# A change to a kernel

A Trainium2 kernel in raw Bass. Each change is traced through the code before it is run; then its result is given, and at the end why.

## The inputs

From the reference program:

~~~python
D_MODEL = 1024
BATCH = 1
SEQ = 256
DEPTH = 2
DEC_BATCH = 8
DEC_SEQ = 4
PAST_LEN = 1024
PAGE_SIZE = 128
N_EVEN = (DEPTH + 1) // 2
N_ODD = DEPTH // 2
EPS = 1e-6
D_A = D_MODEL // 2
CONV_A_WIDTH = 31
GDN_HEADS = 4
GDN_DK = 128
GDN_DV = 128
GDN_CONV = 4
GDN_CHUNK = 64
QKV_W = GDN_HEADS * (2 * GDN_DK + GDN_DV)
IN_AB = 2 * D_A + QKV_W + GDN_HEADS * GDN_DV + 2 * GDN_HEADS
C_PATTERNS = ((128, 1), (512, 4), (2048, 16))
N_GROUPS = len(C_PATTERNS)
C_HEADS = 8
C_HD = D_MODEL // C_HEADS
ROT_DIM = C_HD // 4
ROPE_THETA = 500000.0
ATT_BLOCK = 128
IN_C = 3 * N_GROUPS * C_HEADS * C_HD
PEER_HEADS = 8
N_KEYS = 128
N_EXPERTS = N_KEYS * N_KEYS
PEER_TOPK = 16
PEER_DKEY = 128
PEER_HALF = PEER_DKEY // 2
PEER_BLOCK = 128
PLE_DIM = 256
kernel_name = 'hybrid_conv_delta_dilated_peer_decode_step'
~~~

The reference program's inputs, by name, type and shape:

~~~text
x_prompt: float32 [1, 256, 1024]
x_sample: float32 [8, 4, 1024]
state_conv_a: float32 [1, 8, 30, 512]
state_conv_qkv: float32 [1, 8, 3, 1536]
state_delta: float32 [1, 8, 4, 128, 128]
cache_kv_w128: float32 [1, 8, 128, 2, 8, 128]
cache_kv_w512: float32 [1, 8, 512, 2, 8, 128]
cache_kv_w2048: float32 [1, 8, 1024, 2, 8, 128]
p_prompt: float32 [2, 1, 256, 256]
p_sample: float32 [2, 8, 4, 256]
norm_mix: float32 [2, 1024]
norm_ffn: float32 [2, 1024]
norm_ple: float32 [2, 1024]
norm_final: float32 [1024]
w_in_ab: float32 [1, 1024, 3080]
conv_a_w: float32 [1, 31, 512]
conv_a_b: float32 [1, 512]
ln_a_g: float32 [1, 512]
ln_a_b: float32 [1, 512]
conv_qkv_w: float32 [1, 4, 1536]
a_log: float32 [1, 4]
dt_bias: float32 [1, 4]
gdn_norm_g: float32 [1, 128]
w_out_ab: float32 [1, 1024, 1024]
w_in_c: float32 [1, 1024, 9216]
w_out_c: float32 [1, 1024, 1024]
peer_wq: float32 [2, 1024, 1024]
peer_keys: float32 [2, 8, 2, 128, 64]
peer_u: float32 [2, 16384, 1024]
peer_v: float32 [2, 16384, 1024]
ple_gate: float32 [2, 1024, 1024]
ple_proj: float32 [2, 256, 1024]
~~~

## The kernel

This version passes the check below. Parts that the changes do not touch are left out, as marked.

~~~python
from contextlib import ExitStack
from itertools import chain
import numpy as np
import concourse.bass as bass
from concourse import mybir
F32 = mybir.dt.float32
U32 = mybir.dt.uint32
ALU = mybir.AluOpType
ACT = mybir.ActivationFunctionType
AX_X = mybir.AxisListType.X
D = 1024
KC = D // 128
SEQ, DEC_B, DEC_T = 256, 8, 4
PAST = 1024
NS = DEC_B * DEC_T
NTOK = SEQ + NS
TILES = ((0, 128), (128, 128), (256, NS))
DEPTH = 2
EPS = 1e-6
D_A = 512
CAW = 31
GH, GD = 4, 128
CQW = 4
QKV_W = 1536
IN_AB = 2 * D_A + QKV_W + GH * GD + 2 * GH
CHUNK = 64
PATTERNS = ((128, 1), (512, 4), (2048, 16))
NG, CH, HD = 3, 8, 128
# ... lines 29 to 97 left out
        for gi, (win, dil) in enumerate(PATTERNS):
# ... lines 99 to 112 left out
def first_norm_phase(nc, K, T, hT, ahead):
    x, xs, h, hs, ident = K["x"], K["xs"], K["h"], K["hs"], K["ident"]
    with ExitStack() as ctx:
        P = Phase(nc, ctx, "n0")
        gain, gain_s, four = P.sb("gain", [128, D]), P.sb("gain_s", [128, 256]), P.sb("four", [128, 128])
# ... lines 118 to 125 left out
        with nc.Block() as block:
            @block.sync
            def _(sp):
# ... lines 129 to 134 left out
                sp.dma_start(gain[:], broadcast_rows(T["norm_mix"][0:1, :], D)).then_inc(gain_in, 16)
# ... lines 136 to 139 left out
            def _(pool):
                pool.dma_start(four[:], T["c_four"]).then_inc(four_in, 16)
                pool.dma_start(ident[:], T["c_ident"]).then_inc(ident_in, 16)
            @block.vector
            def _(dve):
# ... lines 145 to 150 left out
                V.tensor_tensor_reduce(out=hs[:], in0=xs[:], in1=xs[:], scale=1.0, scalar=0.0, op0=ALU.mult,
                                       op1=ALU.add, accum_out=st[:, 2, 0:1]).then_inc(part_ready, 1)
# ... lines 153 to 182 left out
            def _(act):
                act.wait_ge(x_in[1], 16)
                nc.scalar.activation(h[:, 1, :], x[:, 1, :], ACT.Square, accum_out=st[:, 1, 0:1]).then_inc(square_done, 1)
                act.wait_ge(mean_ready, 1)
                nc.scalar.activation(st[:, :, 2:3], st[:, :, 1:2], ACT.Sqrt).then_inc(root_ready, 1)
                act.wait_ge(cols_ready, 1)
                nc.scalar.activation(hT[:, :, 0:128], pt[0][:].rearrange("q (k c) -> q k c", k=KC), ACT.Copy)
                act.wait_ge(cols_ready, 3)
                for half in range(2):
                    nc.scalar.activation(hT[:].rearrange("p (j e) n -> p e j n", e=2)[:, half, :, SEQ:],
                                         pt[2][:, half * 128:half * 128 + 128].rearrange("p (j n) -> p j n", j=4),
                                         ACT.Copy)
QC = [4, 5, 6, 7, 0, 1, 2, 3, 8, 9, 10, 11]
AB_COLUMNS = [4, 0, 5, 1, 6, 2, 7, 3] + [8 + n for n in QC] + [20, 21, 22, 23]
def conv_delta_phase(nc, K, T, wring, w_in, w_out_in, mixT, rolls):
    x, h, hT, ident = K["x"], K["h"], K["hT"], K["ident"]
    JOBS_A = [(kind, c) for c in range(4) for kind in ("gate", "value")]
# ... lines 200 to 205 stand in the diff
        def __init__(self, lanes):
            self.heads = [[next(lane), i, lane] for i, lane in enumerate(lanes)]
        def run(self, limit=None):
            while self.heads:
                first = min(self.heads, key=lambda e: e[:2])
                if limit is not None and first[0] >= limit:
                    return
                first[0] = next(first[2], None)
                if first[0] is None:
                    self.heads.remove(first)
    with ExitStack() as ctx:
        P = Phase(nc, ctx, "mix0")
        conv = P.sb("conv", [128, 12, NTOK])
# ... lines 219 to 221 left out
        sqr = early[:, 0:4 * NTOK].rearrange("p (h n) -> p h n", h=4)
        sq, hist = P.sb("sample_q", [128, 12, DEC_B, CQW - 1 + DEC_T]), P.sb("hist_q", [128, 12, DEC_B, CQW - 1])
        last_q, last_a = P.sb("last_q", [128, 12, 3 + DEC_B * 3]), P.sb("last_a", [128, 4, 30 + DEC_B * DEC_T])
        wq, wa = P.sb("taps_q", [128, 12, CQW]), P.sb("taps_a", [128, 4, 34])
# ... lines 226 to 228 left out
        ones, win, scale8, rs = (P.sb("ones", [128, 128]), P.sb("window", [128, 15]), P.sb("head_scale", [8, 1]),
                                 P.sb("roots", [8, NTOK]))
        mean = sig[:, 0, :]
        ca = mixT[:, 0:4, :]
        flat_h = h[:].rearrange("p a b -> p (a b)")
        tail_q, tail_a = flat_h[0:27, 0:1536], flat_h[0:62, 1536:2048]
        vm = flat_h[:, 2048:3072].rearrange("p (b n) -> p b n", b=DEC_B)
        cst, own = P.sb("masks", [128, 1280]), P.sb("owner", [128, DEC_B])
        wab = P.sb("w_ab", [128, KC, 8])
        gate_rows, gn = P.sb("gate_rows", [128, 2, 3, 4]), P.sb("norm_gain", [128, 1])
        S0 = P.sb("S_sample", [128, DEC_B, 4, 128])
        ab, gt = P.sb("ab", [128, 3, 8]), P.sb("g_tmp", [128, 3, 4])
# ... lines 241 to 253 left out
        kd, kd_s = P.sb("k_decay", [128, 2, 4, 128]), P.sb("k_decay_s", [128, 128])
        qe = P.sb("q_exp", [128, 2, 4, 128])
        qz, wz = P.sb("q_wide_s", [128, DEC_B, 4, 32]), P.sb("w_wide_s", [128, DEC_B, 4, 32])
        M = conv[:].rearrange("p c n -> p (c n)")[:, 0:1536].rearrange("p (m h n) -> p m h n", m=3, h=GH)
        S = P.sb("S", [128, 4, 4, 128])
        u_s, vs, os_ = P.sb("u_s", [128, 128]), P.sb("v_new_s", [128, 128]), P.sb("o_s", [128, 128])
        og = conv[:].rearrange("p c n -> p (c n)")[:, 1536:1536 + 4 * NTOK].rearrange("p (h n) -> p h n", h=GH)
        banks = P.ps("banks", [128, 4096])
        bank = [banks[:, i * 512:(i + 1) * 512] for i in range(8)]
        heads = [b.rearrange("q (h c) -> q h c", h=4) for b in bank]
        low = [b[:, 0:256].rearrange("q (h c) -> q h c", h=4) for b in bank]
        high = [b[:, 256:512].rearrange("q (h c) -> q h c", h=4) for b in bank]
# ... lines 266 to 273 left out
        dve_steps, act_steps, pool_steps, stored = (P.sem(n) for n in ("dve_steps", "act_steps", "pool_steps", "stored"))
# ... lines 275 to 278 left out
        padded, last_q_ready, tail_q_ready, tail_q_out, last_a_ready, tail_a_ready, tail_a_out = (
            P.sem(n) for n in ("padded", "last_q_ready", "tail_q_ready", "tail_q_out", "last_a_ready", "tail_a_ready",
                               "tail_a_out"))
        samples_done, moved = P.sem("samples_done"), P.sem("moved")
        sig_done, glu_done, gate_done, ca_ready, mean_ready, centred, spare_ready, var_ready, ln_args, ln_root, ya_ready, ya_done = (
            P.sem(n) for n in ("sig_done", "glu_done", "gate_done", "ca_ready", "mean_ready", "centred", "spare_ready",
# ... lines 285 to 290 left out
        p_ready, p_copied, xx_ready, xx_done, k_rows, rk_done, v_rows, rv_done, solved, uw_done = (
            per_tile(n) for n in ("p_ready", "p_copied", "xx_ready", "xx_done", "k_rows", "rk_done", "v_rows", "rv_done",
                                  "solved", "uw_done"))
        cleared, qz_done, wS_ready, vs_done, os_ready, os_copied, oT_ready, vm_done, s_update, s_added = (
            P.sem(n) for n in ("cleared", "qz_done", "wS_ready", "vs_done", "os_ready", "os_copied", "oT_ready",
                               "vm_done", "s_update", "s_added"))
        state_ready, state_out, m_ready, m_done, q_ready, q_done = (
            P.sem(n) for n in ("state_ready", "state_out", "m_ready", "m_done", "q_ready", "q_done"))
        o_part, o_ready, sqr_done, sqr_s_done, og_done, og_s_done = (
            P.sem(n) for n in ("o_part", "o_ready", "sqr_done", "sqr_s_done", "og_done", "og_s_done"))
        osum_ready, oargs_done, oroot_done, orecip_done, owide_ready = (
            P.sem(n) for n in ("osum_ready", "oargs_done", "oroot_done", "orecip_done", "owide_ready"))
        acc_of = lambda j: bank[6 + j % 2][:, 0:NTOK]
        wpiece = wring[:].rearrange("p c k n -> p (c k n)").rearrange("p (s k n) -> p s k n", s=4, k=KC)
        spare = lambda c: (sig if c < 2 else sqs)[:, c % 2, :]
        half = lambda c: slice(c * CHUNK, (c + 1) * CHUNK)
        chunk_of = lambda n: (n // 2, half(n % 2))
        by_sample = lambda ap: ap.rearrange("p (h b t) -> p h b t", h=GH, b=DEC_B)
        PART = (slice(0, 128), slice(128, NTOK))
# ... lines 310 to 313 left out
        with nc.Block() as block:
            @block.sync
            def _(sp):
# ... lines 317 to 328 left out
                sp.dma_start(win[:], T["c_window"]).then_inc(delta_in, 16)
                sp.dma_start(scale8[:], T["c_head_scale"]).then_inc(delta_in, 16)
                sp.dma_start(gn[:], T["gdn_norm_g"].rearrange("a n -> n a")).then_inc(delta_in, 16)
                sp.dma_start(wa[:], T["taps_a"]).then_inc(a_in, 16)
# ... lines 333 to 335 left out
                for s in range(4, 12):
                    sp.wait_ge(col_ready, 2 * (s - 3))
                    sp.dma_start(wpiece[:, s % 4], T["w_ab"][:, s]).then_inc(w_in[s % 4], 16)
                    if s == 9:
                        sp.dma_start(S0[:].rearrange("p b h n -> p (b h n)"), T["state_rows"]).then_inc(state_in, 16)
                    roll(1)
# ... lines 342 to 348 stand in the diff
                def column(j):
                    s = j // 2
                    if j % 2 == 0:
                        pe.wait_ge(w_in[s % 4], 16 * (s // 4 + 1))
                    if j >= 2:
                        kind, c = JOBS_A[j - 2]
                        pe.wait_ge({"gate": sig_done, "value": glu_done, "qkv": z_ready, "out": gate_done}[kind], c + 1)
# ... lines 356 to 380 left out
                def tile(t):
# ... lines 382 to 400 left out
                    last.then_inc(k_rows[t], 1)
                    for lev in range(6):
                        if lev == 2:
# ... lines 404 to 408 left out
                            last.then_inc(v_rows[t], 1)
# ... lines 410 to 443 left out
                def samples():
# ... lines 445 to 457 left out
                    mm(a[:, 0:128], Lm_s[:, 0, :], ident[:], start=True, stop=True).then_inc(p_ready[2], 1)
# ... lines 459 to 464 left out
                    last.then_inc(k_rows[2], 1)
# ... lines 466 to 479 left out
                    for bb in range(DEC_B):
                        for hd in range(GH):
                            last = mm(b[32 * hd:32 * hd + 32, 128:256], wz[:, bb, hd, :], S0[:, bb, hd, :],
                                      start=(bb == 0), stop=(bb == DEC_B - 1))
                    last.then_inc(wS_ready, 1)
                    yield 22.3
                    pe.wait_ge(vs_done, 1)
                    pe.wait_ge(qz_done, 1)
                    for bb in range(DEC_B):
# ... lines 489 to 512 stand in the diff
                            key += 0.5
# ... lines 514 to 547 stand in the diff
                        last = mm(heads[to][:, hd, :], kd[r, t, hd, :], R[r, t, hd, 0, :], start=(hd == 0),
                                  stop=(n == 0 and hd == GH - 1))
                    return last
                def move(n, to):
                    t, r = chunk_of(n)
                    for hd in range(GH):
                        last = mm(heads[to][:, hd, :], R[r, t, hd, 1, :], kd[r, t, hd, :], start=True, stop=True)
                    last.then_inc(m_ready, 1)
                def carry(n, to):
                    for hd in range(GH):
                        last = mm(heads[to][:, hd, :], M[:, n - 1, hd, :], S[:, n - 1, hd, :], start=False, stop=(hd == GH - 1))
                    last.then_inc(state_ready, 1)
                def query_part(n, dst):
                    t, r = chunk_of(n)
                    for hd in range(GH):
                        last = mm(dst[:, hd, :], R[r, t, hd, 1, :], inT[r, t, hd, :], start=True, stop=True)
                    return last
                def intra(n, dst, first, final):
                    t, r = chunk_of(n)
                    for hd in range(GH):
                        last = mm(dst[:, hd, :], R[r, t, hd, 0, :], inT[r, t, hd, :], start=(first and hd == 0),
                                  stop=(final and hd == GH - 1))
                    return last
                def inter(n, dst):
                    t, r = chunk_of(n)
                    for hd in range(GH):
                        mm(dst[:, hd, :], S[:, n - 1, hd, :], qe[:, t, hd, r], start=False, stop=False)
                def main():
                    yield CHAIN + 1
                    pe.wait_ge(uw_done[0], 2)
                    gain(0, 0).then_inc(state_ready, 1)
                    move(1, 1)
# ... lines 580 to 626 stand in the diff
                    for hd in range(GH):
                        last = mm(heads[1][:, hd, :], over(ident[0:8, hd], 1, 128), rs[:, 0:128], start=True, stop=True)
                    last.then_inc(owide_ready, 1)
                    yield CHAIN + 10
                    pe.wait_ge(orecip_done, 2)
                    pe.wait_ge(og_done, 2)
                    pe.wait_ge(state_out, 4)
                    for hd in range(GH):
                        dst = bank[hd // 2 * 2][:, hd % 2 * 160:hd % 2 * 160 + 160]
                        last = mm(dst, over(ident[0:8, hd], 1, 128), rs[:, 128:NTOK], start=True, stop=True)
# ... lines 637 to 640 left out
                for t, (o, p) in enumerate(TILES[0:2]):
                    for k in range(KC):
                        mm(bank[0][0:p, t * 8:t * 8 + 8], hT[:, k, o:o + p], wab[:, k, :], start=(k == 0), stop=(k == KC - 1))
                for k in range(KC):
                    for hd in range(GH):
# ... lines 646 to 652 stand in the diff
                lanes.run(CROSS)
                for j in range(6, 11):
                    whole(j)
                for j in range(11, 19):
# ... lines 657 to 662 left out
                lanes.run()
            @block.scalar
            def _(act):
# ... lines 666 to 676 left out
                def silu(i):
                    act.wait_ge(conv_done, i + 1)
                    A(conv[:, QC[i], :], conv[:, QC[i], :], ACT.Silu).then_inc(silu_done, 1)
                    if i < 8:
# ... lines 681 to 683 left out
                        A(sqs[:, i % 2, :], conv[:, QC[i], :], ACT.Square).then_inc(square_done, 1)
# ... lines 685 to 699 left out
                def gate_out(c):
                    act.wait_ge(col_ready, FIRST_OUT + c + 1)
                    A(mixT[:, 4 + c, :], acc_of(FIRST_OUT + c), ACT.Silu).then_inc(gate_done, 1)
                def tile(t):
                    for lev in range(1, 6):
                        yield level_key(lev) + 0.5
                        act.wait_ge(p_ready[t], lev + 1)
                        A(P1[:, t], low[2 * t], ACT.Copy).then_inc(p_copied[t], 1)
                    yield CHAIN + 0.5
                    act.wait_ge(solved[t], 1)
                    A(R[:, t, 2:4], bank[2 * t + 1].rearrange("p (h s n) -> p h s n", h=2, s=2), ACT.Copy
                      ).then_inc(uw_done[t], 1)
                def gates():
                    for c, key in enumerate((10.2, 16.2, 20.2, 23.3)):
                        if c == 1:
                            yield 12.9
                            silu(11)
# ... lines 717 to 766 stand in the diff
                sigmoid(1)
                ch.step(A(gate_rows[:, 1], gate_rows[:, 1], ACT.Exp))
                ch(A(gt[:], gt[:], ACT.Exp, scale=-1.0))
                A(gt[:], gt[:], ACT.Ln, bias=1.0).then_inc(soft_ready, 1)
# ... lines 771 to 777 left out
                    take(i)
                    silu(i - 2)
                act.wait_ge(eps_done, 1)
                A(rs[:], rs[:], ACT.Sqrt).then_inc(root_done, 1)
# ... lines 782 to 788 stand in the diff
                ch = Chain(pool, pool_steps)
                G = nc.gpsimd
                G.memset(pq[:, :, 0:3], 0.0).then_inc(padded, 1)
                pool.wait_ge(q_in, 32)
# ... lines 793 to 795 left out
                for c in range(4):
# ... lines 797 to 799 left out
                    taps_of = over(over(wa[:, c, 0:CAW], 1, DEC_T), 1, DEC_B)
                    dst = ca[:, c, SEQ:]
# ... lines 802 to 808 left out
                    G.tensor_scalar(dst, dst, wa[:, c, 31:32], None, ALU.add).then_inc(samples_done, 1)
# ... lines 810 to 822 left out
                G.tensor_copy(last_q[:, :, 0:3], pq[:, :, SEQ:SEQ + 3]).then_inc(last_q_ready, 1)
                G.tensor_copy(last_q[:, :, 3:27].rearrange("p c (b t) -> p c b t", b=DEC_B),
                              sq[:, :, :, DEC_T:]).then_inc(last_q_ready, 1)
                pool.wait_ge(last_q_ready, 2)
# ... lines 827 to 833 left out
                pool.dma_start(wring[:, 1], T["w_out0"][:, 1]).then_inc(w_out_in[1], 16)
                pool.wait_ge(tail_q_out, 3)
                pool.dma_start(T["out_conv_qkv_p"][0, 0], tail_q[0:3, :]).then_inc(stored, 16)
                pool.dma_start(T["out_conv_qkv_s"][0], tail_q[3:27, :]).then_inc(stored, 16)
# ... lines 838 to 846 stand in the diff
            @block.vector
            def _(dve):
                ch = Chain(dve, dve_steps)
                V = nc.vector
                TT, TS, STT = V.tensor_tensor, V.tensor_scalar, V.scalar_tensor_tensor
                begin_at = (0, 19, 31, 36)
                taps = sorted(((c, k) for c in range(4) for k in range(CAW)), key=lambda e: (begin_at[e[0]] + e[1], e[0]))
                tapped = {}
                def tap(n=1):
                    for _ in range(n):
                        if not taps:
                            return
                        c, k = taps.pop(0)
# ... lines 860 to 908 left out
                def normalize(i):
                    dve.wait_ge(wide_ready, i + 1)
                    dve.wait_ge(silu_done, i + 1)
                    TT(conv[:, QC[i], :], conv[:, QC[i], :], bank[1 + i % 5][:, 0:NTOK], ALU.mult).then_inc(norm_done, 1)
                def tile(t):
# ... lines 914 to 925 left out
                    TT(gc[t][:, 3, :], gc[t][:, 1, :], gc[t][:, 0, :], ALU.subtract).then_inc(args_ready[t], 1)
# ... lines 927 to 932 left out
                    TT(inT[:, t], qk, dec[:, t, 0], ALU.mult).then_inc(l_ready[t], 1)
# ... lines 934 to 940 left out
                    TT(XX[:, t, 0], over(id64, 1, GH), low[2 * t], ALU.subtract).then_inc(xx_done[t], 1)
                    yield level_key(0) + 1
                    ch(TT(gc[t][:, 4, :], gc[t][:, 2, :], beta[:, t, :], ALU.mult))
                    dve.wait_ge(k_rows[t], 1)
                    ch.step(TT(R[:, t, :, 1, :], b, over(gc[t][:, 4, :], 2, 128), ALU.mult))
                    TT(kd[:, t], b, over(gc[t][:, 3, :], 2, 128), ALU.mult).then_inc(rk_done[t], 1)
                    for lev in range(1, 6):
# ... lines 948 to 950 left out
                        if lev < 5:
                            d = XX[:, t].rearrange("p s h n -> p (s h n)")
                            TT(d, d, a, ALU.subtract).then_inc(xx_done[t], 1)
                        else:
                            TT(XX[:, t, 0], XX[:, t, 0], low[2 * t], ALU.subtract).then_inc(xx_done[t], 1)
                        if lev == 2:
                            yield level_key(2) + 1.7
                            dve.wait_ge(v_rows[t], 1)
                            TT(R[:, t, :, 0, :], b, over(beta[:, t, :], 2, 128), ALU.mult).then_inc(rv_done[t], 1)
# ... lines 960 to 965 left out
                def samples():
# ... lines 967 to 973 left out
                    TT(gc[2][:, 3, :], gc[2][:, 1, :], gc[2][:, 0, :], ALU.subtract).then_inc(args_ready[2], 1)
# ... lines 975 to 983 left out
                    TT(XX_s[:, 1, :], ident[:], Lm_s[:, 0, :], ALU.subtract).then_inc(l_ready[2], 1)
# ... lines 985 to 987 left out
                    TT(XX_s[:, 0, :], ident[:], a[:, 0:128], ALU.subtract).then_inc(xx_done[2], 1)
                    yield 17.2
                    ch(TT(gc[2][:, 4, :], gc[2][:, 2, :], beta[:, 2, 0:1], ALU.mult))
                    dve.wait_ge(k_rows[2], 1)
                    ch.step(TS(R_s[:, 1, :], b[:, 0:128], gc[2][:, 4, 0:1], None, ALU.mult))
                    ch.step(TS(kd_s[:], b[:, 0:128], gc[2][:, 3, 0:1], None, ALU.mult))
                    TS(R_s[:, 0, :], b[:, 128:256], beta[:, 2, 0:1], None, ALU.mult).then_inc(rk_done[2], 1)
# ... lines 995 to 998 left out
                    TT(diagonal(qz), conv[:, 0:4, SEQ:].rearrange("p h (b t) -> p h b t", b=DEC_B), by_sample(eg_s[:]),
# ... lines 1000 to 1003 left out
                    TT(XX_s[:, 0, :], XX_s[:, 0, :], a[:, 0:128], ALU.subtract).then_inc(xx_done[2], 1)
                    yield 19.8
                    dve.wait_ge(solved[2], 1)
                    ch.step(V.tensor_copy(u_s[:], a[:, 0:128]))
                    V.tensor_copy(diagonal(wz), by_sample(b[:, 0:128])).then_inc(uw_done[2], 1)
                    yield 21.8
# ... lines 1010 to 1058 stand in the diff
                    ch.settle()
                    dve.sem_inc(ya_ready, 1)
                def carry(n, at):
                    t, r = chunk_of(n)
                    dve.wait_ge(m_ready, n)
                    for hd in range(GH):
                        last = STT(out=M[:, n - 1, hd, :], in0=ident[:], scalar=eg[:, t, hd, r.stop - 1:r.stop],
                                   in1=heads[at][:, hd, :], op0=ALU.mult, op1=ALU.subtract)
                    last.then_inc(m_done, 1)
                def main():
                    yield CHAIN + 1
                    dve.wait_ge(k_rows[2], 1)
                    dve.wait_ge(v_rows[0], 1)
                    dve.wait_ge(v_rows[1], 1)
                    ch.settle()
                    dve.wait_ge(qz_done, 1)
# ... lines 1075 to 1092 stand in the diff
                        view = lambda ap: ap[:, :, part * 128:part * 128 + 128].rearrange("p h (c n) -> p h c n", c=2)
                        for c in range(2):
                            cols = slice(part * 128 + c * CHUNK, part * 128 + (c + 1) * CHUNK)
                            last = STT(out=og[:, :, cols], in0=(low, high)[c][at], scalar=gn[:, 0:1],
                                       in1=mixT[:, 4:8, cols], op0=ALU.mult, op1=ALU.mult)
# ... lines 1098 to 1109 stand in the diff
                        yield CHAIN + 10.5 + part
                        dve.wait_ge(owide_ready, part + 1)
                        dve.wait_ge(og_done, part + 1)
                        if part:
                            dve.wait_ge(og_s_done, 1)
# ... lines 1115 to 1117 left out
                            ch.step(TT(pair(mixT[:, 4:8, PART[1]]), pair(og[:, :, PART[1]]), wide, ALU.mult))
                        else:
                            ch.step(TT(mixT[:, 4:8, PART[0]], og[:, :, PART[0]], heads[1], ALU.mult))
                ch.step(V.memset(ab[:], 0.0))
                ch.step(V.memset(ones[:], 1.0))
# ... lines 1123 to 1133 left out
                TT(gt[:], gt[:], ab[:, :, 4:8], ALU.max).then_inc(ab_copied, 1)
# ... lines 1135 to 1139 left out
                STT(out=g[:], in0=gt[:], scalar=-1.0, in1=gate_rows[:, 1], op0=ALU.mult, op1=ALU.mult).then_inc(g_ready, 1)
# ... lines 1141 to 1143 left out
                lanes = Lanes([tile(0), tile(1), samples(), main(), branch()])
# ... lines 1145 to 1150 left out
                TS(rs[:], bank[0][0:8, 0:NTOK], 1.0, EPS, ALU.mult, ALU.add).then_inc(eps_done, 1)
# ... lines 1152 to 1155 left out
                TS(rs[:], rs[:], scale8[:, 0:1], None, ALU.mult).then_inc(rs_ready, 1)
# ... lines 1157 to 1169 left out
NORMS = [("ffn", 0), ("ffn", 2), ("ffn", 1), ("ple", 0), ("next", 0), ("ple", 1), ("next", 1), ("ple", 2), ("next", 2)]
# ... lines 1171 to 1173 left out
def tail_phase(nc, K, T, layer, wring, following, w_out_there=None, copies=()):
    x, xs, h, hs, hT, mixT, ident = (K[n] for n in ("x", "xs", "h", "hs", "hT", "mixT", "ident"))
# ... lines 1176 to 1178 left out
    at = {which: i for i, which in enumerate(NORMS)}
    turned = [which for which in NORMS if which[0] != "next" or not last_layer]
    turn_at = {which: i for i, which in enumerate(turned)}
    with ExitStack() as ctx:
# ... lines 1183 to 1190 left out
        part, partf = P.sb("part", [128, 2, PAIR], U32), P.sb("part_f", [128, 2, PAIR])
# ... lines 1192 to 1213 left out
        gain_in, gain_s_in, four_in, next_in, const_in, ple_in, w_emb_in, hs_in, stored = (
            P.sem(n) for n in ("gain_in", "gain_s_in", "four_in", "next_in", "const_in", "ple_in", "w_emb_in", "hs_in", "stored"))
# ... lines 1216 to 1218 left out
        o_ready, q_ready, q_copied, score_ready, exp_ready, dot_ready, diag_ready, slot_done = (
            P.sem(n) for n in ("o_ready", "q_ready", "q_copied", "score_ready", "exp_ready", "dot_ready",
                               "diag_ready", "slot_done"))
        dve_steps, act_steps, gate_done, tanh_ready, taken = (
            P.sem(n) for n in ("dve_steps", "act_steps", "gate_done", "tanh_ready", "taken"))
# ... lines 1224 to 1232 left out
        with nc.Block() as block:
            @block.vector
            def _(dve):
                ch = Chain(dve, dve_steps)
                V = nc.vector
                def square_sum(kind, g):
# ... lines 1239 to 1244 left out
                    else:
                        V.tensor_tensor_reduce(out=hs[:], in0=xs[:], in1=xs[:], scale=1.0, scalar=0.0, op0=ALU.mult,
                                               op1=ALU.add, accum_out=st[:, q, 0:1]).then_inc(part_ready, 1)
                def mean(kind, g):
# ... lines 1249 to 1255 left out
                    V.tensor_scalar(st[:, q, 1:2], src, 1.0 / D, EPS, ALU.mult, ALU.add).then_inc(mean_ready, 1)
                def scaled(kind, g):
# ... lines 1258 to 1266 left out
                    if g < 2:
                        gain = gain_b if kind == "ple" else gain_a
                        V.scalar_tensor_tensor(out=h[:, g, :], in0=x[:, g, :], scalar=st[:, q, 3:4], in1=gain[:],
                                               op0=ALU.mult, op1=ALU.mult).then_inc(rows_ready, 1)
                    else:
                        gain = gain_s[:, ("ffn", "ple", "next").index(kind), :]
                        V.scalar_tensor_tensor(out=hs[:], in0=xs[:], scalar=st[:, q, 3:4], in1=gain,
                                               op0=ALU.mult, op1=ALU.mult).then_inc(rows_ready, 1)
                def add_out(g, c):
                    if g < 2:
                        cols = slice(c * 512, (c + 1) * 512)
                        dve.wait_ge(o_ready, 1 + 3 * g + c)
                        ch.step(V.tensor_tensor(x[:, g, cols], x[:, g, cols], acc[g][:, cols], ALU.add))
                    else:
                        dve.wait_ge(o_ready, 3)
# ... lines 1282 to 1288 left out
                def add_ple(g, c):
# ... lines 1290 to 1294 left out
                    V.scalar_tensor_tensor(out=to, in0=s, scalar=0.5, in1=to, op0=ALU.mult,
                                           op1=ALU.add).then_inc(taken, 1)
# ... lines 1297 to 1439 left out
                def dot_product(n):
# ... lines 1441 to 1445 left out
                    V.tensor_tensor_reduce(out=u, in0=u, in1=h[:, g, :], scale=1.0, scalar=0.0, op0=ALU.mult,
                                           op1=ALU.add, accum_out=dots[:, n:n + 1]).then_inc(dot_ready, 1)
# ... lines 1448 to 1514 left out
            def _(act):
                ch = Chain(act, act_steps)
                A = nc.scalar.activation
                def root(kind, g):
                    q = at[kind, g]
                    act.wait_ge(mean_ready, q + 1)
                    A(st[:, q, 2:3], st[:, q, 1:2], ACT.Sqrt).then_inc(root_ready, 1)
# ... lines 1522 to 1844 left out
HH = CH // 2
# ... lines 1846 to 1855 left out
def dilated_phase(nc, K, T, wring, w_in, mixT, w_out_in, late_out):
    hT, h, ident = K["hT"], K["h"], K["ident"]
# ... lines 1858 to 1860 left out
        half, kind, g = SECTION(JOBS[n][0])
# ... lines 1862 to 1867 left out
    with ExitStack() as ctx:
# ... lines 1869 to 1882 left out
        v_rows = flat[:, 2560:2944].rearrange("p (g e) -> p g e", g=NG)
# ... lines 1884 to 1916 left out
        with nc.Block() as block:
# ... lines 1918 to 2130 left out
            def _(dve):
# ... lines 2132 to 2134 left out
                def rotate(n):
# ... lines 2136 to 2138 left out
                    heads = HH if t < 2 else 1
# ... lines 2140 to 2373 left out
            def _(sp):
                def store(n):
# ... lines 2376 to 2378 left out
                    heads = slice(half * HH, half * HH + HH)
# ... lines 2380 to 2449 left out
def build(nc, T):
    with ExitStack() as ctx:
        P = Phase(nc, ctx, "all", clears=False)
        K = {"x": P.sb("x", [128, 2, D]), "xs": P.sb("xs", [128, 256]), "ident": P.sb("ident", [128, 128]),
# ... lines 2454 to 2487 left out
def roll_cache(eng, T, gi, cache_out, samples=range(DEC_B)):
# ... lines 2489 to 2497 left out
def kernel(**inputs):
# ... lines 2499 to 2506 left out
    heads = lambda p: np.asarray(inputs[p][0]).reshape(1, GH)
# ... lines 2508 to 2512 left out
    cols = lambda a: np.ascontiguousarray(np.moveaxis(np.asarray(a).reshape(*np.shape(a)[:-1], -1, 128), (-1, -2), (0, 1)))
# ... lines 2514 to 2544 left out
    T = {k: nc.dram_tensor(f"in_{k}", a.shape, mybir.dt.from_np(a.dtype), kind="ExternalInput").ap()
         for k, a in arrays.items()}
# ... lines 2547 to 2551 left out
~~~

## The check

Each version is built for the chip and then run in the instruction-level simulator with its race detector on. The run must end, and the outputs must be finite and agree with the reference within bounds. A version can fail by a data race, a semaphore race, a deadlock, NaN or inf, wrong values, a read of memory that it has not written, or a refusal by the build. The simulator fills memory that was never written with NaN and refuses most reads of bytes that still belong to an earlier tile.

## Change 1, to the kernel above

~~~diff
--- before.py
+++ after.py
@@ -200,6 +200,7 @@
     JOBS_A += [("qkv", i) for i in range(12)] + [("out", c) for c in range(4)]
     FIRST_QKV, FIRST_OUT = 8, 20
     LEVELS = (6, 6, 2)
+    UPDATE_AT = (4, 6, 6, 4)
     GATES, CROSS, CHAIN = 0, 10, 24
     level_key = lambda lev: 12 + 2 * lev
     class Lanes:
@@ -342,7 +343,7 @@
                 sp.dma_start(T["out_conv_a_s"][0, :, 0:26, :], T["state_conv_a"][0, :, 4:30, :]).then_inc(moved, 16)
                 roll(len(late))
                 sp.wait_ge(moved, 16)
-                sp.wait_ge(stored, 16 * (5 + DEC_B))
+                sp.wait_ge(stored, 16 * (5 + GH))
             @block.tensor
             def _(pe):
                 mm = nc.tensor.matmul
@@ -489,24 +490,38 @@
                         for hd in range(GH):
                             mm(a[32 * hd:32 * hd + 32, 0:128], qz[:, bb, hd, :], S0[:, bb, hd, :], start=(bb == 0), stop=False)
                     mm(a[:, 0:128], inT_s[:], vs[:], start=False, stop=True).then_inc(os_ready, 1)
-                    yield CHAIN + 0.4
+                    yield 22.9
                     pe.wait_ge(os_copied, 1)
-                    nc.tensor.transpose(b[:, 0:128], os_[:], ident[:]).then_inc(oT_ready, 1)
+                    pe.wait_ge(ln_args, 1)
+                    nc.tensor.transpose(bank[6][:, 0:128], os_[:], ident[:]).then_inc(oT_ready, 1)
                     for hd in range(GH):
                         r = slice(32 * hd, 32 * hd + 32)
-                        yield CHAIN + (1.7, 2.7, 3.7, 5.7)[hd]
+                        yield (23.2, CHAIN + 1.7, CHAIN + 5.5, CHAIN + 8.5)[hd]
                         if hd == 0:
                             pe.wait_ge(vm_done, 1)
+                        elif hd == 1:
                             pe.wait_ge(og_s_done, 1)
+                            pe.wait_ge(gate_done, 4)
+                        elif hd == 2:
+                            pe.wait_ge(s_added, 2)
                         else:
-                            pe.wait_ge(s_added, hd)
+                            pe.wait_ge(s_added, 3)
+                            pe.wait_ge(m_done, 3)
+                            pe.wait_ge(q_done, 2)
                         for hf in range(2):
-                            last = mm(bank[4 + hf], kd_s[r, :], vm[r, hf * 4:hf * 4 + 4, :], start=True, stop=True)
+                            last = mm(bank[UPDATE_AT[hd] + hf], kd_s[r, :], vm[r, hf * 4:hf * 4 + 4, :],
+                                      start=True, stop=True)
                         last.then_inc(s_update, 1)
                 def columns():
                     key = CROSS + 1.5
                     for j in (21, 22, 23):
                         steps = column(j)
+                        yield key
+                        if j == 22:
+                            pe.wait_ge(tail_q_out, 1)
+                        if j == 23:
+                            pe.wait_ge(tail_q_out, 3)
+                            pe.wait_ge(tail_a_out, 1)
                         for _ in range(KC):
                             yield key
                             next(steps)
@@ -514,34 +529,39 @@
                         for _ in steps:
                             pass
                 def branch():
-                    yield CHAIN + 0.6
+                    yield 20.6
                     pe.wait_ge(gate_done, 3)
                     pe.wait_ge(ca_ready, 1)
                     for c in range(4):
                         last = mm(bank[6][:, 0:NTOK], ones[:], ca[:, c, :], start=(c == 0), stop=(c == 3))
                     last.then_inc(mean_ready, 1)
-                    yield CHAIN + 1.4
-                    pe.wait_ge(gate_done, 4)
+                    yield 21.6
+                    pe.wait_ge(centred, 4)
                     for c in range(4):
                         pe.wait_ge(spare_ready, c + 1)
-                        last = mm(bank[7][:, 0:NTOK], ones[:], spare(c), start=(c == 0), stop=(c == 3))
+                        last = mm(bank[6][:, 0:NTOK], ones[:], spare(c), start=(c == 0), stop=(c == 3))
                     last.then_inc(var_ready, 1)
-                    for part in range(3):
-                        yield CHAIN + 2.6 + part
-                        pe.wait_ge(last_q_ready, 2)
-                        pe.wait_ge(ln_args, 1)
-                        if part:
-                            pe.wait_ge(tail_q_out, part)
+                def tails():
+                    for part, key, at in ((0, 13.2, 6), (1, 16.4, 7), (2, 18.6, 7)):
+                        yield key
+                        if part == 0:
+                            pe.wait_ge(last_q_ready, 2)
+                            pe.wait_ge(gate_done, 1)
+                        elif part == 1:
+                            pe.wait_ge(gate_done, 2)
+                        else:
+                            pe.wait_ge(tail_a_out, 1)
                         for c in range(4):
-                            last = nc.tensor.transpose(bank[6 + part % 2][0:27, c * 128:c * 128 + 128],
+                            last = nc.tensor.transpose(bank[at][0:27, c * 128:c * 128 + 128],
                                                        last_q[:, 4 * part + c, :], ident[:])
                         last.then_inc(tail_q_ready, 1)
-                    yield CHAIN + 5.6
-                    pe.wait_ge(last_a_ready, 2)
-                    pe.wait_ge(tail_q_out, 3)
-                    for c in range(4):
-                        last = nc.tensor.transpose(bank[7][0:62, c * 128:c * 128 + 128], last_a[:, c, :], ident[:])
-                    last.then_inc(tail_a_ready, 1)
+                        if part == 1:
+                            yield 17.6
+                            pe.wait_ge(last_a_ready, 2)
+                            pe.wait_ge(tail_q_out, 2)
+                            for c in range(4):
+                                last = nc.tensor.transpose(bank[7][0:62, c * 128:c * 128 + 128], last_a[:, c, :], ident[:])
+                            last.then_inc(tail_a_ready, 1)
                 def gain(n, to):
                     t, r = chunk_of(n)
                     for hd in range(GH):
@@ -580,47 +600,49 @@
                     pe.wait_ge(uw_done[1], 2)
                     gain(1, 2)
                     move(2, 3)
+                    pe.wait_ge(s_added, 1)
+                    query_part(1, low[5])
+                    query_part(3, high[5]).then_inc(q_ready, 1)
+                    query_part(2, low[4]).then_inc(q_ready, 1)
                     yield CHAIN + 2
                     pe.wait_ge(state_out, 1)
                     pe.wait_ge(m_done, 1)
                     carry(1, 2)
-                    move(3, 0)
-                    query_part(1, low[1])
-                    query_part(3, high[1]).then_inc(q_ready, 1)
+                    gain(2, 0)
+                    intra(0, low[1], True, False).then_inc(o_part, 1)
                     yield CHAIN + 3
                     pe.wait_ge(m_done, 2)
-                    gain(2, 3)
+                    intra(2, low[3], True, False).then_inc(o_part, 1)
                     pe.wait_ge(state_out, 2)
-                    carry(2, 3)
-                    pe.wait_ge(m_done, 3)
-                    query_part(2, low[0]).then_inc(q_ready, 1)
+                    carry(2, 0)
                     yield CHAIN + 4
                     pe.wait_ge(q_done, 1)
-                    intra(0, low[1], True, False).then_inc(o_part, 1)
                     inter(1, high[1])
                     pe.wait_ge(o_part, 1)
                     intra(1, high[1], False, True).then_inc(o_ready, 1)
+                    move(3, 5)
+                    gain(3, 2)
+                    pe.wait_ge(q_done, 2)
+                    inter(2, low[3])
                     yield CHAIN + 5
-                    pe.wait_ge(q_done, 2)
-                    intra(2, low[0], True, False).then_inc(o_part, 1)
-                    inter(2, low[0])
                     pe.wait_ge(state_out, 3)
-                    inter(3, high[0])
+                    inter(3, high[3])
                     pe.wait_ge(o_part, 2)
-                    intra(3, high[0], False, True).then_inc(o_ready, 1)
-                    gain(3, 2)
-                    carry(3, 2)
+                    intra(3, high[3], False, True).then_inc(o_ready, 1)
                     for part in range(2):
-                        yield CHAIN + 6 + 2 * part
+                        yield CHAIN + 6 + part
                         pe.wait_ge(sqr_done, part + 1)
                         if part:
                             pe.wait_ge(sqr_s_done, 1)
                             pe.wait_ge(oargs_done, 1)
                         cols = PART[part]
                         for hd in range(GH):
-                            last = mm(bank[3][0:8, cols], win[:, 7 - hd:15 - hd], sqr[:, hd, cols], start=(hd == 0),
+                            last = mm(bank[0][0:8, cols], win[:, 7 - hd:15 - hd], sqr[:, hd, cols], start=(hd == 0),
                                       stop=(hd == GH - 1))
                         last.then_inc(osum_ready, 1)
+                    yield CHAIN + 8
+                    pe.wait_ge(m_done, 3)
+                    carry(3, 2)
                     yield CHAIN + 9
                     pe.wait_ge(orecip_done, 1)
                     pe.wait_ge(og_done, 1)
@@ -646,7 +668,7 @@
                         last = mm(bank[0][32 * hd:32 * hd + 32, 16:18], hT[:, k, SEQ:],
                                   wab[:, k, :].rearrange("p (a h) -> p h a", h=GH)[:, hd, :], start=(k == 0), stop=(k == KC - 1))
                 last.then_inc(ab_ready, 1)
-                lanes = Lanes([tile(0), tile(1), samples(), main(), branch(), columns()])
+                lanes = Lanes([tile(0), tile(1), samples(), main(), branch(), tails(), columns()])
                 for j in range(2, 6):
                     whole(j)
                 pe.wait_ge(delta_in, 16 * 5)
@@ -717,50 +739,54 @@
                         yield key
                         gate_out(c)
                 def samples():
-                    yield CHAIN + 0.7
+                    yield 23.35
                     act.wait_ge(oT_ready, 1)
-                    A(sqr[:, :, SEQ:], bank[5][:, 0:128].rearrange("p (h n) -> p h n", h=GH), ACT.Square
+                    A(sqr[:, :, SEQ:], bank[6][:, 0:128].rearrange("p (h n) -> p h n", h=GH), ACT.Square
                       ).then_inc(sqr_s_done, 1)
                 def branch():
-                    yield CHAIN + 1.2
+                    yield 21.2
                     for c in range(4):
                         act.wait_ge(centred, c + 1)
                         A(spare(c), ca[:, c, :], ACT.Square).then_inc(spare_ready, 1)
-                    yield CHAIN + 2.2
+                    yield 22.2
+                    act.wait_ge(ln_args, 1)
+                    A(mean, mean, ACT.Sqrt).then_inc(ln_root, 1)
+                    yield 23.6
+                    act.wait_ge(ya_ready, 1)
+                    for c in range(4):
+                        A(ca[:, c, :], ca[:, c, :], ACT.Silu, scale=wa[:, c, 32:33], bias=wa[:, c, 33:34]).then_inc(ya_done, 1)
+                    yield 23.9
+                    A(gt[0:8, 0, 0:1], scale8[:], ACT.Sqrt)
+                def tails():
+                    yield 12.95
                     A(last_a[:, :, 0:30], pa[:, :, SEQ:SEQ + 30], ACT.Copy).then_inc(last_a_ready, 1)
                     A(last_a[:, :, 30:62].rearrange("p c (b t) -> p c b t", b=DEC_B),
                       sa[:, :, :, 30:34], ACT.Copy).then_inc(last_a_ready, 1)
-                    act.wait_ge(ln_args, 1)
-                    A(mean, mean, ACT.Sqrt).then_inc(ln_root, 1)
-                    for part in range(3):
-                        yield CHAIN + 2.8 + part
+                    for part, key, at in ((0, 13.7, 6), (1, 16.7, 7), (2, 19.1, 7)):
+                        yield key
                         act.wait_ge(tail_q_ready, part + 1)
-                        A(tail_q[:, part * 512:part * 512 + 512], bank[6 + part % 2][0:27, :], ACT.Copy
-                          ).then_inc(tail_q_out, 1)
-                    yield CHAIN + 5.8
-                    act.wait_ge(tail_a_ready, 1)
-                    A(tail_a, bank[7][0:62, :], ACT.Copy).then_inc(tail_a_out, 1)
+                        A(tail_q[:, part * 512:part * 512 + 512], bank[at][0:27, :], ACT.Copy).then_inc(tail_q_out, 1)
+                        if part == 1:
+                            yield 18.1
+                            act.wait_ge(tail_a_ready, 1)
+                            A(tail_a, bank[7][0:62, :], ACT.Copy).then_inc(tail_a_out, 1)
                 def main():
-                    for n, at in ((0, 0), (1, 2), (2, 3)):
+                    for n, at in ((0, 0), (1, 2), (2, 0)):
                         yield CHAIN + 1.5 + n
                         act.wait_ge(state_ready, n + 1)
                         A(S[:, n], heads[at], ACT.Copy).then_inc(state_out, 1)
-                    for part, at in ((0, 1), (1, 0)):
+                    for part, at in ((0, 1), (1, 3)):
                         yield CHAIN + 4.5 + part
                         act.wait_ge(o_ready, part + 1)
                         A(sqr[:, :, part * 128:part * 128 + 128].rearrange("p h (c n) -> p c h n", c=2),
                           bank[at].rearrange("p (c h n) -> p c h n", c=2, h=GH), ACT.Square).then_inc(sqr_done, 1)
-                    yield CHAIN + 6
-                    act.wait_ge(state_ready, 4)
-                    A(S[:, 3], heads[2], ACT.Copy).then_inc(state_out, 1)
                     for part in range(2):
                         yield CHAIN + 7 + part
                         act.wait_ge(oargs_done, part + 1)
                         A(rs[:, PART[part]], rs[:, PART[part]], ACT.Sqrt).then_inc(oroot_done, 1)
-                    yield CHAIN + 20
-                    act.wait_ge(ya_ready, 1)
-                    for c in range(4):
-                        A(ca[:, c, :], ca[:, c, :], ACT.Silu, scale=wa[:, c, 32:33], bias=wa[:, c, 33:34]).then_inc(ya_done, 1)
+                    yield CHAIN + 9
+                    act.wait_ge(state_ready, 4)
+                    A(S[:, 3], heads[2], ACT.Copy).then_inc(state_out, 1)
                 sigmoid(0)
                 act.wait_ge(ab_copied, 1)
                 ch.step(A(beta[:], ab[:, :, 0:4], ACT.Sigmoid))
@@ -782,7 +808,7 @@
                 take(11)
                 silu(9)
                 silu(10)
-                Lanes([tile(0), tile(1), main(), gates(), samples(), branch()]).run()
+                Lanes([tile(0), tile(1), main(), gates(), samples(), branch(), tails()]).run()
                 act.wait_ge(ya_done, 4)
             @block.gpsimd
             def _(pool):
@@ -838,9 +864,9 @@
                 pool.wait_ge(tail_a_out, 1)
                 pool.dma_start(T["out_conv_a_p"][0, 0], tail_a[0:30, :]).then_inc(stored, 16)
                 pool.dma_start(T["out_conv_a_s"][0, :, 26:30, :], tail_a[30:62, :]).then_inc(stored, 16)
-                pool.wait_ge(s_added, GH)
-                for b in range(DEC_B):
-                    pool.dma_start(T["out_delta_s"][0, b].rearrange("h k v -> k h v"), S0[:, b, :, :]
+                for h in range(GH):
+                    pool.wait_ge(s_added, h + 1)
+                    pool.dma_start(T["out_delta_s"][0][:, h].rearrange("b k v -> k b v"), S0[:, :, h, :]
                                    ).then_inc(stored, 16)
                 pool.wait_ge(state_out, 4)
                 pool.dma_start(T["out_delta_p"][0, 0].rearrange("h k v -> k h v"), S[:, 3]).then_inc(stored, 16)
@@ -1010,49 +1036,54 @@
                     dve.wait_ge(wS_ready, 1)
                     ch.settle()
                     TT(vs[:], u_s[:], b[:, 128:256], ALU.subtract).then_inc(vs_done, 1)
-                    yield CHAIN + 0.1
+                    yield 22.5
                     dve.wait_ge(os_ready, 1)
                     V.tensor_copy(os_[:], a[:, 0:128]).then_inc(os_copied, 1)
+                    yield 22.6
                     dve.wait_ge(vs_done, 1)
                     TT(vm, over(vs[:], 1, DEC_B), over(own[:], 2, 128), ALU.mult).then_inc(vm_done, 1)
-                    yield CHAIN + 1.65
+                    yield 23.45
                     dve.wait_ge(sqr_s_done, 1)
                     dve.wait_ge(gate_done, 4)
-                    STT(out=og[:, :, SEQ:], in0=b[:, 0:128].rearrange("p (h n) -> p h n", h=GH), scalar=gn[:, 0:1],
+                    dve.wait_ge(k_rows[2], 1)
+                    dve.wait_ge(v_rows[0], 1)
+                    dve.wait_ge(v_rows[1], 1)
+                    STT(out=og[:, :, SEQ:], in0=bank[6][:, 0:128].rearrange("p (h n) -> p h n", h=GH), scalar=gn[:, 0:1],
                         in1=mixT[:, 4:8, SEQ:], op0=ALU.mult, op1=ALU.mult).then_inc(og_s_done, 1)
                     for h in range(GH):
-                        yield CHAIN + (2.55, 3.6, 4.3, 6.2)[h]
+                        yield (23.7, CHAIN + 4, CHAIN + 6.7, CHAIN + 8.7)[h]
                         dve.wait_ge(s_update, h + 1)
                         for b8 in range(DEC_B):
                             col = 32 * h + DEC_T * b8 + DEC_T - 1
                             last = STT(out=S0[:, b8, h, :], in0=S0[:, b8, h, :], scalar=eg_s[:, col:col + 1],
-                                       in1=heads[4 + b8 // 4][:, b8 % 4, :], op0=ALU.mult, op1=ALU.add)
+                                       in1=heads[UPDATE_AT[h] + b8 // 4][:, b8 % 4, :], op0=ALU.mult, op1=ALU.add)
                         last.then_inc(s_added, 1)
                 def branch():
                     key = level_key(0) + 0.6
                     yield key
                     for _ in convolve(11):
                         yield key
-                    step = (CHAIN - 0.5 - key) / len(taps)
+                    step = (20.3 - key) / len(taps)
                     while taps:
                         key += step
                         yield key
                         tap()
-                    yield CHAIN - 0.3
+                    yield 20.4
                     ch.settle()
                     dve.wait_ge(samples_done, 4)
                     dve.sem_inc(ca_ready, 1)
-                    yield CHAIN + 0.9
+                    yield 20.9
                     dve.wait_ge(mean_ready, 1)
                     for c in range(4):
                         STT(out=ca[:, c, :], in0=bank[6][:, 0:NTOK], scalar=-1.0 / D_A, in1=ca[:, c, :],
                             op0=ALU.mult, op1=ALU.add).then_inc(centred, 1)
-                    yield CHAIN + 1.9
+                    yield 21.9
                     dve.wait_ge(var_ready, 1)
-                    TS(mean, bank[7][:, 0:NTOK], 1.0 / D_A, EPS, ALU.mult, ALU.add).then_inc(ln_args, 1)
-                    yield CHAIN + 3.7
+                    TS(mean, bank[6][:, 0:NTOK], 1.0 / D_A, EPS, ALU.mult, ALU.add).then_inc(ln_args, 1)
+                    yield 22.55
                     dve.wait_ge(ln_root, 1)
                     ch(V.reciprocal(mean, mean))
+                    yield 22.7
                     dve.wait_ge(centred, 4)
                     for c in range(4):
                         ch.step(TT(ca[:, c, :], ca[:, c, :], mean, ALU.mult))
@@ -1075,18 +1106,17 @@
                     carry(1, 1)
                     carry(2, 3)
                     yield CHAIN + 2.5
-                    carry(3, 0)
                     dve.wait_ge(q_ready, 1)
                     for i, n in enumerate((1, 3)):
                         t, r = chunk_of(n)
-                        last = TT(qe[:, t, :, r], qe[:, t, :, r], (low, high)[i][1], ALU.subtract)
+                        last = TT(qe[:, t, :, r], qe[:, t, :, r], (low, high)[i][5], ALU.subtract)
                         if i == 0:
                             ch.step(last)
                     last.then_inc(q_done, 1)
                     yield CHAIN + 3.5
                     dve.wait_ge(q_ready, 2)
-                    TT(qe[:, 1, :, half(0)], qe[:, 1, :, half(0)], low[0], ALU.subtract).then_inc(q_done, 1)
-                    for part, at in ((0, 1), (1, 0)):
+                    TT(qe[:, 1, :, half(0)], qe[:, 1, :, half(0)], low[4], ALU.subtract).then_inc(q_done, 1)
+                    for part, at in ((0, 1), (1, 3)):
                         yield CHAIN + 4.6 + part
                         dve.wait_ge(sqr_done, part + 1)
                         dve.wait_ge(gate_done, 4)
@@ -1098,12 +1128,13 @@
                             if c == 0:
                                 ch.step(last)
                         last.then_inc(og_done, 1)
+                    carry(3, 5)
                     for part in range(2):
                         yield CHAIN + 6.5 + part
                         dve.wait_ge(osum_ready, part + 1)
-                        TS(rs[:, PART[part]], bank[3][0:8, PART[part]], 1.0 / GD, EPS, ALU.mult, ALU.add).then_inc(oargs_done, 1)
+                        TS(rs[:, PART[part]], bank[0][0:8, PART[part]], 1.0 / GD, EPS, ALU.mult, ALU.add).then_inc(oargs_done, 1)
                     for part in range(2):
-                        yield CHAIN + 8.5 + part
+                        yield CHAIN + (7.4, 8.9)[part]
                         dve.wait_ge(oroot_done, part + 1)
                         V.reciprocal(rs[:, PART[part]], rs[:, PART[part]]).then_inc(orecip_done, 1)
                     for part in range(2):
~~~

### Trace

1. Hunks in order.
- `UPDATE_AT = (4, 6, 6, 4)`: first bank of each head's sample-state update.
- SP: `stored` total 16*(5+GH).
- PE samples: oT moves to bank 6, updates to banks 4/5, 6/7, 6/7, 4/5, with new keys and waits.
- PE columns: waits on `tail_q_out` and `tail_a_out` before columns 22 and 23.
- PE branch/tails: mean and variance in bank 6 at 20.6/21.6; transposes in banks 6, 7, 7, 7.
- PE main: queries to banks 4/5, states 0, 2, 0, 2, move(3) to bank 5, outputs in banks 1 and 3, `osum` in bank 0.
- ACT: matching moves, plus a Sqrt into `gt`.
- Pool: `S0` stored per head.
- DVE: matching moves; `og_s` earlier with three waits.

2. `stored`. Pool increments: two tail_q, two tail_a, one `out_delta_p`, and now four heads, so 9. SP waits 16*(5+4)=144. Each store pairs `S0[:, :, h, :]` [128,8,128] with "b k v -> k b v" [128,8,128] and follows `pool.wait_ge(s_added, h + 1)`. Counts and shapes agree.

3. Banks 6/7 up to key 23. acc_of: columns 20, 22 use bank 6; 21, 23 use bank 7. Column 21 runs at 11.5–15.0, 22 at 15.5–19.0, 23 at 19.5–23.0.
- Tail 0 (PE 13.2, bank 6) waits `gate_done` 1, so column 20 was read. ACT copies it at 13.7; column 22 waits `tail_q_out` 1.
- Tail 1 (16.4, bank 7) waits `gate_done` 2 (ACT 16.2). tail_a (17.6) waits `tail_q_out` 2 (16.7). Tail 2 (18.6) waits `tail_a_out` 1 (18.1). Column 23 waits `tail_q_out` 3 (19.1).
Open accumulations and transposes sit in different banks, so no start flag clears another group's bits.

4. Does ACT at 12.95 read `pa` and `sa` before they are written? The old copy came after `centred`. `pa[:, :, SEQ:SEQ+30]` and `sa[..., 30:34]` look like GLU results, whose writing lines are left out. PE's `column(j)` waits for JOBS_A[j-2]; column 9 waits `glu_done` 4, and ACT has taken later columns through `col_ready`. The order passes DVE to PE to ACT, provided the hidden GLU increment covers both writes.

5. `last_q_ready` is now needed at 13.2 rather than 26.6. Pool's copies precede its waits on tails and its output-weight load. Lines 810 to 822 are left out; printed Pool lines show no wait on a later PE step.

6. Branch chain by key: DVE 20.4 `ca_ready`; PE 20.6 with `gate_done` 3 (ACT 20.2, column 22 ended 19.0); DVE 20.9 `centred`; ACT 21.2; PE 21.6 waits `centred` 4, so bank 6 was read before reuse; DVE 21.9 `ln_args`; ACT 22.2; DVE 22.55, 22.7; ACT 23.6. Every wait looks back to a smaller key. `spare(0)` equals `mean`, but DVE writes it only after `var_ready`.

7. Samples. PE 22.9 waits `os_copied` (DVE 22.5) and `ln_args`, freeing bank 6 for oT. ACT squares it at 23.35, DVE reads it at 23.45 after `sqr_s_done`, so ACT and DVE do not overlap on the bank. Head 0 (23.2) writes banks 4/5 after `vm_done`; `os_` and `vs` reads came before. Head 1 writes 6/7 after `og_s_done` and `gate_done` 4. Head 2 waits `s_added` 2. Head 3 writes 4/5 after `s_added` 3, `m_done` 3, `q_done` 2. Different row tiles therefore never write one bank together, the hazard the Trainium skill's PSUM page describes.

8. Does early `og_s` overwrite live conv data? `og` covers flat 1536 to 2688, conv chunks 5 to 9 (k and v). Waits `k_rows[2]`, `v_rows[0]`, `v_rows[1]` follow the printed row transposes; PE matmuls complete in program order by the TensorE page, so earlier k rows are finished too. The queries (chunks 0–3) and conv 11 (from 3168) lie outside.

9. Early `sqr[:, :, SEQ:]` lies in `early`, whose other views are hidden. ACT's `oT_ready` follows `ln_args`, which follows `ca_ready`, raised after DVE's `ch.settle()` and Pool's `samples_done` 4. Tap readers are finished.

10. Main, with n by hand. PE 25: gain(0,0), move(1,1), gain(1,2), move(2,3), then `s_added` 1 (DVE 23.7) before queries: chunk 1 in low[5], 3 in high[5], 2 in low[4]. DVE reads `(low, high)[i][5]` and `low[4]`, matching.
- PE 26: `state_out` 1 frees bank 0 for gain(2,0); `m_done` 1 frees bank 1 for intra(0).
- PE 27: `m_done` 2 frees bank 3 for intra(2); `state_out` 2 precedes carry(2,0).
- PE 28: `q_done` 1 frees bank 5 for move(3,5); bank 2 was freed by `state_out` 2, then gain(3,2). `q_done` 2 precedes inter(2).
- PE 29: `state_out` 3 precedes inter(3, high[3]).
Bits: intra(0) and intra(2) start their banks, so the high halves begin clear; inter overwrites and intra adds. Bank 2 keeps gain(3) until carry(3) at 32 with no other start there.

11. End. `osum` in bank 0 follows `state_out` 3; part 1 waits `oargs_done` 1, so its start and DVE's read are ordered. carry(3,5) on DVE 29.6 has `m_ready` 3 from PE 28. DVE main yields 31.4 after 31.5; the lane simply continues, with `oroot_done` 1 from ACT 31. ACT 33 copies state 4 from PE 32; PE 34 uses banks 0 and 2 after `state_out` 4 and `orecip_done` 2. No cycle appears.

12. The new `A(gt[0:8, 0, 0:1], scale8[:], ACT.Sqrt)`: [8,1] to [8,1], both SBUF. No printed step after it reads `gt`; the gate computation fed `g_ready` long before, with PE and ACT waits between. `scale8` arrived under `delta_in`, waited by PE before the chain. ch(reciprocal) split from its use by `yield 22.7`: other uses, such as Exp then Ln on `gt`, require `ch(...)` to wait itself, so interleaving vm is harmless.

13. Weighing: no fault is found on the printed lines. The riskiest new access is `og_s` over conv, closed by `dve.wait_ge(v_rows[1], 1)` with its companions. Residual doubt lies in hidden Pool waits before `last_q_ready` and in hidden aliases. The expectation is that this version will pass.

Verdict before the run: it passes the check (chance of passing: 82 in 100).

### Result

The version passed the check. It also gave the right result on a Trainium2 chip.

## Why change 1 passed

A near version failed with a data race:

~~~text
PsumBankConflict: PSUM bank conflict (core 0): PE WRITE(mix0_banks) and the earlier DVE READ(mix0_banks) both use PSUM bank 6, partitions 0-31, and nothing orders them: the earlier instruction is DVE instruction #326 and engine PE is only synchronized with DVE instructions through #323.
[cut]
~~~

From that version to this one:

~~~diff
--- before.py
+++ after.py
@@ -537,4 +537,5 @@
                     last.then_inc(mean_ready, 1)
                     yield 21.6
+                    pe.wait_ge(centred, 4)
                     for c in range(4):
                         pe.wait_ge(spare_ready, c + 1)
~~~

The change moves the variance sums from `bank[7]` to `bank[6]`, the bank that holds the channel sums. DVE reads those sums in four `STT(out=ca[:, c, :], in0=bank[6][:, 0:NTOK], ...)` instructions, each incrementing `centred`.

The loop's own wait does not cover them all. Before the first matmul PE waits `spare_ready` 1. ACT raises that after `act.wait_ge(centred, c + 1)` with c = 0, so it proves only the first DVE read complete. The other three could still be reading bank 6 as PE writes it. `pe.wait_ge(centred, 4)` closes all four.

The near version lacks exactly that line. Its message says PE was synchronized with DVE only through #323 while #326 had read bank 6. Likely these are the first and fourth `STT`: the ids are three apart, as are those reads. The rule is in the message: a PE write and a DVE read of the same bank and partitions need an order. The Trainium skill's PSUM page agrees: such overlap raises `PSUM_COLLISION`, whatever the columns.

Before the change the sums were in bank 6 and the variance in bank 7, so those reads and the variance write used different banks. This version also ran correctly on a chip. The near version on a chip: not run.

The trace in hindsight. Step 6 decided the point the near run exposes: "PE 21.6 waits `centred` 4, so bank 6 was read before reuse". It did not note that `spare_ready` 1 alone would cover just one of four reads, and step 13 named `og_s` as the riskiest access instead.

Step 8 is false in "the printed row transposes": only the increments such as `last.then_inc(v_rows[t], 1)` are printed; the row-producing instructions are left out.

Steps 4, 5 and 9 rested partly on left-out lines (the GLU writes, Pool's earlier waits, the views of `early`). Step 12 guessed how `ch(...)` waits, since `Chain` is not printed. The pass settles these doubts for the checked run. The recounted totals hold: 9 stores give 144, and `og` spans 1536 to 2688.

To carry over. When an accumulation is moved into a PSUM bank that another engine reads in several instructions, check that the writer waits for the last read; a wait inside the loop, passed on through a third engine, may prove only the first.
